# A change to a kernel

A Trainium2 kernel in raw Bass. Each change is traced through the code before it is run; then its result is given, and at the end why.

## The inputs

From the reference program:

~~~python
D_MODEL = 1024
BATCH = 1
SEQ = 512
DEPTH = 2
GRID_W = 64
CTX_LEN = 256
HEAD_DIM = 64
NA_HEADS = 6
NA_DIM = NA_HEADS * HEAD_DIM
NA_ROWS = 8
NA_COLS = 16
NA_QBLOCK = 16
NA_KSPAN = 32
HG_HEADS = 6
HG_DK = 64
HG_DV = 64
HG_DIM = HG_HEADS * HG_DV
HG_CHUNK = 64
CONV_DIM = 256
CONV_WIDTH = 3
MIX_DIM = NA_DIM + HG_DIM + CONV_DIM
N_EXPERTS = 16
EXPERT_DIM = 512
EC_CAPACITY_FACTOR = 2
ROPE_BASE = 10000.0
NORM_EPS = 1e-6
N_MOD = 6
N_A_LAYERS = DEPTH // 2
N_B_LAYERS = DEPTH - N_A_LAYERS
A_HEADS = D_MODEL // (2 * HEAD_DIM)
A_VDIM = 2 * HEAD_DIM
A_QK_WIDTH = A_HEADS * 2 * HEAD_DIM
A_V_WIDTH = A_HEADS * A_VDIM
B_HEADS = D_MODEL // HEAD_DIM
B_WIDTH = B_HEADS * HEAD_DIM
FFN_HIDDEN = 256 * ((8 * D_MODEL // 3 + 255) // 256)
BLOCK_Q = 128
NUM_BUCKETS = 32
MAX_DISTANCE = 128
N_MOD_2 = 9
EPS = 1e-6
_drawn_inputs = setup_inputs
def setup_inputs(seed=0):
    out = dict(first_inputs(seed))
    for name, value in second_inputs(seed + 1).items():
        if name != "x":
            out[name + "_2"] = value
    return out
def setup_inputs(seed=0):
    import zlib
    import numpy as np
    out = dict(_drawn_inputs(seed))
    spreads = {}
    factors = {'na_q_norm': 8.0,
     'na_k_norm': 8.0,
     'na_rpb': 6.395,
     'hg_norm': 3.269,
     'norm_g_2': 7.381,
     'a_lambda_2': 37.638,
     'a_subln_g_2': 25.517,
     'kv_ada_b_2': 7.976,
     'kv_norm_g_2': 8.0,
     'final_g_2': 8.079}
    for name, (base, spread) in spreads.items():
        noise = np.random.default_rng([zlib.crc32(name.encode()), seed]).standard_normal(out[name].shape)
        drawn = base * np.exp(spread * noise) if base else spread * noise
        out[name] = jnp.asarray(drawn.astype(out[name].dtype))
    for name, factor in factors.items():
        out[name] = (out[name] * factor).astype(out[name].dtype)
    return out
~~~

## The kernel

This version passes the check below. Parts that the changes do not touch are left out, as marked.

~~~python
from contextlib import ExitStack
import numpy as np
import concourse.bass as bass
from concourse import mybir
F32 = mybir.dt.float32
I32 = mybir.dt.int32
U32 = mybir.dt.uint32
F32R = mybir.dt.float32r
ALU = mybir.AluOpType
ACT = mybir.ActivationFunctionType
AX = mybir.AxisListType.X
P = 128
# ... lines 13 to 59 left out
def const_columns():
    at, col = {}, 0
    for name, n in [("ident", P), ("ones", P), ("blk", P), ("iota", NLAT), ("ctx0", 1),
# ... lines 63 to 66 left out
CCOL, N_CONST = const_columns()
def constants():
# ... lines 69 to 71 left out
    put("ident", np.eye(P, dtype=np.float32))
    put("ones", np.ones((P, P), np.float32))
# ... lines 74 to 134 left out
MOD_FIRST = {name: sum(n for _, n in MOD_FAMILIES[:i]) for i, (name, _) in enumerate(MOD_FAMILIES)}
N_SHIFT, N_SCALE = 8, 8
class Signal:
    def __init__(self, ctx, nc, name):
        self.sem = ctx.enter_context(nc.semaphore(name))
        self.count = 0
    def reserve(self, n):
        base = self.count
        self.count += n
        return base
def build(nc, wtile, wahead, wmod, wshift, conds, params, consts, rope, onehot, biases, x_in, out, dbg=None, dbg_name="X", upto=99, limit=10 ** 9):
    with ExitStack() as ctx:
# ... lines 147 to 169 left out
        psum = ctx.enter_context(nc.psum_tensor("psum", [P, 8 * 512], F32))
        bank = [psum[:, 512 * i:512 * i + 512] for i in range(8)]
# ... lines 172 to 191 left out
        probsT_ready, probsT_copied = sig("probsT_ready"), sig("probsT_copied")
# ... lines 193 to 243 left out
        cn = lambda name, a, b: con[:, CCOL[name] + a:CCOL[name] + b]
        ident = cn("ident", 0, P)
        ones = cn("ones", 0, P)
        blk = cn("blk", 0, P)
# ... lines 248 to 262 left out
        def stage(flowing=False, **programs):
            start = {e: s.count for e, s in done.items()}
# ... lines 265 to 275 left out
        def chain(eng, s, ins):
            ins.then_inc(s.sem, 1)
            s.reserve(1)
            eng.wait_ge(s.sem, s.count)
# ... lines 280 to 288 left out
        def _(sp):
# ... lines 290 to 312 left out
            def refill(i, count):
                for j in range(count):
# ... lines 315 to 328 left out
        def add_bias(eng, which, width, col, n, bias):
            for w in range(width):
# ... lines 331 to 333 left out
        class Modulation:
            def __init__(self, runs, buffers, crows, steps, ready=0):
                self.jobs = [(MOD_FIRST[name] + i, which, col + i, width) for name, first, n, which, col, width in runs for i in range(first, first + n)]
# ... lines 337 to 340 left out
            def fetch(self, eng):
                nb = len(self.buffers)
                for i, (tile, which, col, width) in enumerate(self.jobs):
# ... lines 344 to 346 left out
            def apply(self, eng, step):
                n, nb = len(self.jobs), len(self.buffers)
                for i, (tile, which, col, width) in enumerate(self.jobs):
                    if i * self.steps // n == step:
# ... lines 351 to 353 left out
                        crows = self.crows[0:2] if width == 2 else self.crows[-1:]
# ... lines 355 to 418 left out
        class LoadedSquares:
            banks, on_gpsimd = (6, 7), False
            def __init__(self):
                self.b_ready, self.b_sum = square_ready.reserve(KT), squares_summed.reserve(1)
                self.b_root = root_ready.count
# ... lines 424 to 433 left out
            def ten(self, eng):
# ... lines 435 to 441 left out
                nc.tensor.matmul(bank[5][:, 0:2], ones[0:DH, :], LAM[0][0:DH, :], start=True, stop=True).then_inc(rel_ready.sem, 1)
# ... lines 443 to 446 left out
                for a, b, w in token_parts(True):
                    mm = nc.tensor.matmul(bank[6 + w][:, 0:b - a], ones, Hv[:, 0, a:b], start=True, stop=True)
# ... lines 449 to 481 left out
        def inverse_root(eng, sums, out, n):
            for dst, src in sums:
                ins = nc.scalar.activation(dst, src, ACT.Ln, bias=cn("eps", 0, 1), scale=1.0 / n)
# ... lines 485 to 487 left out
        class Squares:
            def __init__(self, updated, with_ctx, buffers, banks=(6, 7), last=(1, 1), by_part=False, freed=None, moved=None, taken=0):
# ... lines 490 to 492 left out
                self.direct = [KT - last[w] for _, _, w in self.parts]
# ... lines 494 to 510 left out
            def early(self, eng, k):
                for _, _, w in self.parts:
                    self.one(eng, k, w)
            def one(self, eng, k, w):
                a, b, _ = self.parts[w]
# ... lines 516 to 536 left out
            def ten(self, eng):
                if self.freed is not None:
                    self.freed(eng)
                for a, b, w in self.parts:
                    out = bank[self.banks[w]][:, 0:b - a]
                    if self.direct[w]:
                        eng.wait_ge(square_added.sem, self.b_added + self.added[self.direct[w] - 1, w] + 1)
                        nc.tensor.matmul(out, ones, self.total[w], start=True, stop=False)
                    for k in range(self.direct[w], KT):
                        eng.wait_ge(square_ready.sem, self.b_ready + self.place[k, w] + 1)
                        mm = nc.tensor.matmul(out, ones, self.square(k, w), start=(k == 0), stop=(k == KT - 1))
# ... lines 548 to 612 left out
        def lines(T, at, n, width):
            return [T[:, at + i * width:at + (i + 1) * width] for i in range(n)]
# ... lines 615 to 657 left out
        def project(name, first, n, src, dest, with_ctx, scale=1.0, weights=None, normed=None, beside=None, form=None, loads=None, needs=None, inside=None, more=0, early=None):
# ... lines 659 to 664 left out
            split_high, split_low, passes, _ = weights or weight_parts(g0, n)
# ... lines 666 to 731 left out
        def project_rows(name, first, groups, width, src, dest, n_tok, weights, freed, beside=None, inside=None):
# ... lines 733 to 735 left out
            split_high, split_low, passes, _ = weights
            ob = lambda c, t: (n_tok * c + t) % 8
            before = lambda c, t: n_tok * c + t - 8
            def ten(eng):
# ... lines 740 to 745 left out
                for j in range(n):
                    c, q = divmod(j, 4)
                    for w_part, x_parts in passes(eng, first + j):
                        last = len(x_parts) == 1
                        for t in range(n_tok):
# ... lines 751 to 756 left out
                            for k in range(2):
                                for x in x_parts:
                                    mm = nc.tensor.matmul(bank[ob(c, t)][:, 0:width], src[1][x](2 * q + k, t * P, (t + 1) * P),
                                                          w_part[:, 512 * k:512 * k + width],
# ... lines 761 to 765 left out
            def sca(eng):
                for j in range(n):
# ... lines 768 to 773 left out
                    if j % 4 == 3:
                        eng.wait_ge(tile_used, g0 + j + 1)
                        for t in range(n_tok):
                            nc.scalar.copy(dest(j // 4, t), bank[ob(j // 4, t)][:, 0:width]).then_inc(act_freed.sem, 1)
# ... lines 778 to 792 left out
        def residual(name, src, gate, with_ctx, parts_at, squares, loaded_x=None, rows=None, begun=None):
# ... lines 794 to 798 left out
            split_high, split_low, passes, _ = weights
# ... lines 800 to 802 left out
            def ten(eng):
                for k in range(KT if rows else 0):
                    if k >= 4:
                        eng.wait_ge(tile_normed.sem, normed[1] + k - 3)
                    for t in range(4):
                        mm = nc.tensor.transpose(turned(k)[:, t * P:(t + 1) * P], rows[0](k, t), ident)
# ... lines 809 to 855 left out
        class InputTiles:
# ... lines 857 to 879 left out
            def sca(self, eng, j):
# ... lines 881 to 885 left out
                for a, b, w in self.items[i][2]:
                    ins = nc.scalar.activation(work[:, a:b], bank[4 + w][:, 0:b - a], ACT.Ln, bias=cn("eps", 0, 1), scale=1.0 / DH)
# ... lines 888 to 890 left out
            def squares(self, eng, j):
# ... lines 892 to 894 left out
                tile, _, parts = self.items[i]
# ... lines 896 to 972 left out
        def attention(units, S, ET, stats, sc_sets, odd_on_act=False, outputs=None, moves=None):
# ... lines 974 to 994 left out
            def ten(eng):
# ... lines 996 to 1005 left out
                def turn(u):
                    eng.wait_ge(exp_ready.sem, b_ex + u + 1)
                    for r, tiles in enumerate(rounds(u)):
# ... lines 1009 to 1011 left out
                        for t in tiles:
                            mm = nc.tensor.transpose(bank[tb[r % 2]][:, (t % 4) * P:(t % 4) * P + P], S[u % 2][:, t * P:(t + 1) * P], ident)
                        mm.then_inc(ready.sem, 1)
                def product(u):
# ... lines 1016 to 1021 left out
                    nt, w = units[u]["nk"] // P, units[u]["width"]
                    probs = lambda m, t: ET[u % 2][:, (m * nt + t) * P:(m * nt + t + 1) * P]
                    if turned[u]:
# ... lines 1025 to 1028 left out
                        for m in range(2):
                            mm = nc.tensor.matmul(ob(u)[64 * m:64 * m + 64, P:2 * P], sm(u)[:, m:m + 1].broadcast_to([P, DH]), ident, start=True, stop=True)
# ... lines 1031 to 1089 left out
            def vec(eng):
# ... lines 1091 to 1105 left out
                for u in range(n + 2):
# ... lines 1107 to 1118 left out
                    if u >= 2:
                        x = u - 2
                        w = units[x]["width"]
# ... lines 1122 to 1139 left out
        def neighbourhood(l):
            units = []
            for pair in range(NA_TILES):
                for j in range(NLAT // P):
# ... lines 1144 to 1151 left out
                    units.append(dict(
                        nk=NTOK, width=DH,
# ... lines 1154 to 1156 left out
                        pv=lambda m, t, pair=pair: VN[:, t, (2 * pair + m) * DH:(2 * pair + m + 1) * DH], out=None, dst=Hv[:, pair, j * P:(j + 1) * P]))
            return units
        def context_attention():
            units = []
            for pair in range(NA_TILES):
                for j in range(NCTX // P):
                    base = (T_Q + pair) * NTOK + NLAT + j * P
                    kbase = (T_K + pair) * NTOK + NLAT
                    units.append(dict(
                        nk=NCTX, width=DH,
                        qk=[(o, 0, NCTX, PB[64 * o:64 * o + 64, base:base + P], PB[64 * o:64 * o + 64, kbase:kbase + NCTX]) for o in range(2)],
                        pre=lambda eng, S, bs: nc.vector.tensor_scalar(S, two_banks(bs, NCTX), DH ** -0.5, None, ALU.mult), pre_a=None,
                        pv=lambda m, t, pair=pair: VN[:, NLAT // P + t, (2 * pair + m) * DH:(2 * pair + m + 1) * DH],
                        out=None, dst=Hv[:, pair, NLAT + j * P:NLAT + (j + 1) * P]))
            return units
        def recurrence(l, need_ctx, moved, reload, weights):
            KK = PB[:, 0:6 * NTOK]
            ZZ = PB[:, T_F * NTOK:(T_F + 6) * NTOK]
            one = cn("ones", 0, 1)
            lbcol = lambda c: lbc[:, c:c + 1]
            lbneg = lambda c: lbc[:, 6 + c:7 + c]
            NC = TT
            cells = [(d, i) for d in range(2) for i in range(3)]
            NCELL = len(cells)
            pieces = [(0, 4 * P, 6 * P), (0, 0, 4 * P)] + [(c, 0, NTOK) for c in range(1, NCELL)]
            NPIECE = len(pieces)
            of = lambda k: pieces[k][0]
            piece = lambda tile, k: tile[:, pieces[k][1]:pieces[k][2]]
            query = lambda k: piece(pt(T_HQ + cells[of(k)][1]), k)
            chunks = lambda k: range(pieces[k][1] // P, pieces[k][2] // P)
            kk = lambda c: KK[:, c * NTOK:(c + 1) * NTOK]
            zz = lambda c: ZZ[:, c * NTOK:(c + 1) * NTOK]
            lf = lambda c: X[:, (c % 2) * NTOK:(c % 2 + 1) * NTOK]
            carry = X[:, 2 * NTOK:3 * NTOK]
            WS = [[PB[:, 6 * NTOK:9 * NTOK]] + [PB[:, (9 + b) * NTOK:(10 + b) * NTOK] for b in range(3)],
                  [PB[:, N_PT * NTOK:(N_PT + 3) * NTOK]] + [H[:, KT * NTOK + b * NTOK:KT * NTOK + (b + 1) * NTOK] for b in range(2)] + [small[:, 0:NTOK]]]
            levels = lambda c: [WS[c % 2][0][:, n * NTOK:(n + 1) * NTOK] for n in range(3)]
            padded = lambda c: spare[:, (c % 2) * NTOK:(c % 2 + 1) * NTOK]
            qd, kd = (lambda c: WS[c % 2][1]), (lambda c: WS[c % 2][2])
            qs = lambda c: WS[c % 2][3] if cells[c][0] else zz(c)
            ks = lambda c: zz(c) if cells[c][0] else WS[c % 2][3]
            kT = [small[:, NTOK + b * P:NTOK + (b + 1) * P] for b in range(2)]
            state = [small[:, NTOK + 2 * P + b * DH:NTOK + 2 * P + (b + 1) * DH] for b in range(2)]
            sacc = [small[:, NTOK + 3 * P + b * 2 * P:NTOK + 3 * P + (b + 1) * 2 * P] for b in range(2)]
            decay = lambda d, i, c: modc[:, 144 + (3 * d + i) * TT + c:145 + (3 * d + i) * TT + c]
            halves = (64, 32, 16)
            by = lambda ap, n: ap.rearrange("p (c t) -> p c t", t=n)
            side = lambda ap, m, z: by(ap, 2 * halves[m])[:, :, z * halves[m]:(z + 1) * halves[m]]
            order = [[4, 5, 0, 1, 2, 3], [5, 4, 3, 2, 1, 0]]
            units = [(c, v, order[d][v], d, i) for c, (d, i) in enumerate(cells) for v in range(NC)]
            n = len(units)
            wanted = [need_ctx or ch < NLAT // P for _, _, ch, _, _ in units]
            leads = [v < NC - 1 for _, v, _, _, _ in units]
            upto_w = [sum(wanted[:u]) for u in range(n + 1)]
            upto_l = [sum(leads[:u]) for u in range(n + 1)]
            tok = lambda u: slice(units[u][2] * P, (units[u][2] + 1) * P)
            nw, nl = sum(wanted), sum(leads)
            b_gl, b_gw, b_gk, b_sc = (z.reserve(NPIECE) for z in (gate_log, gate_low, gate_key, scan_ready))
            b_gs = gate_sig.reserve(NPIECE)
            b_gb, b_gf = (z.reserve(NPIECE) for z in (gate_bound, gate_full)) if l else (0, 0)
            b_ex, b_de, b_ce = expo_ready.reserve(4 * NPIECE), decay_ready.reserve(5 * NPIECE), cell_ready.reserve(NPIECE)
            b_sr, b_bc, b_pr, b_or, b_oc = (z.reserve(nw) for z in (scores_ready, between_copied, probs_ready, out_ready, out_copied))
            b_kt, b_kc, b_su, b_st = (z.reserve(nl) for z in (probsT_ready, probsT_copied, sums_ready, state_ready))
            b_cl = between_cleared.reserve(2)
            heads = token_parts(need_ctx)
            b_hs, b_hm, b_hr, b_ht = head_squared.reserve(3), head_summed.reserve(3 * len(heads)), head_read.reserve(3 * len(heads)), head_root.reserve(3)
            last_tok = heads[-1][1]
            b_hd = head_scaled.reserve(3)
            normed = tile_high.reserve(KT), tile_normed.reserve(KT)
            order_k = [0, 1, 2, 6, 7, 3, 4, 5]
            head_work = lambda i, a, b: pt((15, 16, N_PT)[i], a, b)
            TILE_HIGH = {(5, 2): (0, 1), (5, 3): (2, 6), (5, 4): (7, 3)}
            TILE_LOW = {(5, 3): (0, 1), (5, 4): (2, 6), (5, 5): (7, 3)}
            HEAD_SQUARE = {(4, 2): 0, (5, 1): 1}
            HEAD_SUM = {(4, 4): (0, 0), (4, 5): (0, 1), (5, 2): (1, 0), (5, 3): (1, 1)}
            HEAD_APPLY = {(5, 0): 0}
            between = lambda u, o: bank[2 * (upto_w[u] % 2) + o][:, 0:P]
            within = lambda u, o: bank[2 * (upto_w[u] % 2) + o][:, P:2 * P]
            pair_of = lambda x, a: psum[:, 1024 * (x % 2):1024 * (x % 2) + 1024].rearrange("p (o t) -> p o t", o=2)[:, :, a:a + P]
            outb = lambda u: bank[5]
# ... lines 1237 to 1244 stand in the diff
                        eng.wait_ge(cell_ready.sem, b_ce + c + 2)
                    if wanted[u]:
                        x = upto_w[u]
                        if x >= 2:
                            eng.wait_ge(probs_ready.sem, b_pr + x - 1)
                        if d and x - nw // 2 in (0, 1):
                            eng.wait_ge(between_cleared.sem, b_cl + x - nw // 2 + 1)
                        t0 = ch * P
                        for m, half in enumerate(halves):
                            lv = levels(c)[m]
                            keys = padded(c) if m == 2 else lv
                            for base in range(0, P, 2 * half):
                                kb, qb = base + half * d, base + half * (1 - d)
                                row, rows = (kb, half) if m < 2 else (base, 2 * half)
                                for o in range(2):
                                    r = slice(64 * o, 64 * o + 64)
                                    nc.tensor.matmul(between(u, o)[row:row + rows, qb:qb + half], keys[r, t0 + row:t0 + row + rows],
                                                     lv[r, t0 + qb:t0 + qb + half], start=True, stop=True)
                    if leads[u]:
                        x = upto_l[u]
                        if x >= 1:
                            eng.wait_ge(probsT_copied.sem, b_kc + x)
                        nc.tensor.transpose(bank[4][:, 0:P], ks(c)[:, tok(u)], ident).then_inc(probsT_ready.sem, 1)
                    if wanted[u]:
                        for o in range(2):
                            r = slice(64 * o, 64 * o + 64)
                            mm = nc.tensor.matmul(within(u, o), kd(c)[r, tok(u)], qd(c)[r, tok(u)], start=True, stop=True)
                        mm.then_inc(scores_ready.sem, 1)
                def contribution(u):
                    if not leads[u]:
                        return
                    c, v, ch, d, i = units[u]
                    x = upto_l[u]
                    eng.wait_ge(probsT_copied.sem, b_kc + x + 1)
                    if x >= 1:
                        eng.wait_ge(state_ready.sem, b_st + x)
                    for o in range(2):
                        r = slice(64 * o, 64 * o + 64)
                        mm = nc.tensor.matmul(bank[6][r, 0:DH], keysT(u)[:, r], VI[:, ch, (2 * i + o) * DH:(2 * i + o + 1) * DH], start=True, stop=True)
                    mm.then_inc(sums_ready.sem, 1)
                def output(u):
                    if not wanted[u]:
                        return
                    c, v, ch, d, i = units[u]
                    x = upto_w[u]
                    if x >= 1:
                        eng.wait_ge(out_copied.sem, b_oc + x)
                    eng.wait_ge(probs_ready.sem, b_pr + x + 1)
                    if v:
                        eng.wait_ge(state_ready.sem, b_st + upto_l[u])
                    for o in range(2):
                        mm = nc.tensor.matmul(outb(u)[64 * o:64 * o + 64, 0:P], VI[:, ch, (2 * i + o) * DH:(2 * i + o + 1) * DH],
                                              acc(u)[:, o * P:(o + 1) * P], start=True, stop=(v == 0))
                    for o in range(2 if v else 0):
                        r = slice(64 * o, 64 * o + 64)
                        mm = nc.tensor.matmul(outb(u)[r, 0:P], state[v % 2][r, :], qs(c)[r, tok(u)], start=False, stop=True)
                    mm.then_inc(out_ready.sem, 1)
                scores(0)
                contribution(0)
                for u in range(n):
                    c, v = units[u][0:2]
                    if (c, v) in HEAD_SUM and HEAD_SUM[c, v][1] < len(heads):
# ... lines 1307 to 1314 stand in the diff
                    head_sum_in(eng, 2, x - 1)
            def head_sum_in(eng, i, w):
                x = len(heads) * i + w
                a, b, _ = heads[w]
                if w == 0:
                    eng.wait_ge(head_squared.sem, b_hs + i + 1)
                if x:
                    eng.wait_ge(head_read.sem, b_hr + x)
                nc.tensor.matmul(bank[7][:, 0:b - a], blk, head_work(i, a, b), start=True, stop=True).then_inc(head_summed.sem, 1)
            def sca(eng):
                def magnitude(k):
                    key, raw = piece(kk(of(k)), k), piece(zz(of(k)), k)
                    A(eng, nc.scalar.activation(key, raw, ACT.Abs))
                    nc.scalar.activation(key, key, ACT.Exp, scale=-1.0).then_inc(act_step.sem, 1)
                    act_step.reserve(1)
                    return act_step.count
                def logarithm(k, at):
                    key = piece(kk(of(k)), k)
                    eng.wait_ge(act_step.sem, at)
                    nc.scalar.activation(key, key, ACT.Ln, bias=one).then_inc(gate_log.sem, 1)
                def complement(k):
                    key, low = piece(kk(of(k)), k), piece(lf(of(k)), k)
                    eng.wait_ge(gate_key.sem, b_gk + k + 1)
                    if l:
                        nc.scalar.activation(low, low, ACT.Exp)
                    nc.scalar.activation(key, key, ACT.Exp, scale=-1.0).then_inc(gate_sig.sem, 1)
                def bounded(k):
                    low = piece(lf(of(k)), k)
                    eng.wait_ge(gate_bound.sem, b_gb + k + 1)
                    nc.scalar.activation(low, low, ACT.Ln).then_inc(gate_full.sem, 1)
                def level_decay(k, m):
                    c = of(k)
                    d = cells[c][0]
                    lv = piece(levels(c)[m], k)
                    wide = piece(padded(c), k) if m == 2 else lv
                    eng.wait_ge(expo_ready.sem, b_ex + 4 * k + m + 1)
                    nc.scalar.activation(side(lv, m, 1 - d), side(lv, m, 1 - d), ACT.Exp)
                    nc.scalar.activation(side(wide, m, d), side(lv, m, d), ACT.Exp, scale=-1.0).then_inc(decay_ready.sem, 1)
                def near_decay(k):
                    q, key = piece(qd(of(k)), k), piece(kd(of(k)), k)
                    eng.wait_ge(expo_ready.sem, b_ex + 4 * k + 4)
                    nc.scalar.activation(key, q, ACT.Exp, scale=-1.0)
                    nc.scalar.activation(q, q, ACT.Exp).then_inc(decay_ready.sem, 1)
                def far_decay(k):
                    c = of(k)
                    d = cells[c][0]
                    ends = slice(c * TT + chunks(k)[0], c * TT + chunks(k)[-1] + 1)
                    nc.scalar.activation(modc[:, 144 + ends.start:144 + ends.stop], coef[:, ends], ACT.Exp)
                    for t in chunks(k):
                        cols = slice(t * P, (t + 1) * P)
                        ins = nc.scalar.activation(WS[c % 2][3][:, cols], zz(c)[:, cols], ACT.Exp, bias=coef[:, c * TT + t:c * TT + t + 1], scale=1.0 if d else -1.0)
                    A(eng, ins)
                    scan = piece(zz(c), k)
                    nc.scalar.activation(scan, scan, ACT.Exp, scale=-1.0 if d else 1.0).then_inc(decay_ready.sem, 1)
                def keys(u):
                    if leads[u]:
                        x = upto_l[u]
                        eng.wait_ge(probsT_ready.sem, b_kt + x + 1)
                        if x >= 2:
                            eng.wait_ge(sums_ready.sem, b_su + x - 1)
                        nc.scalar.copy(keysT(u), bank[4][:, 0:P]).then_inc(probsT_copied.sem, 1)
                def copy_between(u):
                    if wanted[u]:
                        x = upto_w[u]
                        if x >= 2:
                            eng.wait_ge(out_ready.sem, b_or + x - 1)
                        eng.wait_ge(scores_ready.sem, b_sr + x + 1)
                        nc.scalar.copy(acc(u).rearrange("p (o t) -> p o t", o=2), pair_of(x, 0)).then_inc(between_copied.sem, 1)
                def take(u):
                    c, v, ch, d, i = units[u]
                    if wanted[u] and d == 0:
                        eng.wait_ge(out_ready.sem, b_or + upto_w[u] + 1)
                        nc.scalar.copy(Hv[:, 3 + i, tok(u)], outb(u)[:, 0:P]).then_inc(out_copied.sem, 1)
                def head_square(i):
                    eng.wait_ge(out_copied.sem, b_oc + upto_w[(4 + i) * NC])
                    nc.scalar.activation(head_work(i, 0, last_tok), Hv[:, 3 + i, 0:last_tok], ACT.Square).then_inc(head_squared.sem, 1)
                def head_log(i, w):
                    x = len(heads) * i + w
                    a, b, _ = heads[w]
                    eng.wait_ge(head_summed.sem, b_hm + x + 1)
                    nc.scalar.activation(head_work(i, a, b), bank[7][:, 0:b - a], ACT.Ln, bias=cn("eps", 0, 1), scale=1.0 / DH).then_inc(head_read.sem, 1)
# ... lines 1396 to 1419 left out
                for u in range(n):
                    c, v = units[u][0:2]
                    near, far, third = c + 1 < NCELL, c + 2 < NCELL, c + 3 < NCELL
# ... lines 1423 to 1470 left out
            def vec(eng):
# ... lines 1472 to 1528 left out
                def masked(u):
# ... lines 1530 to 1533 left out
                    mask = cn("masks", d * P, (d + 1) * P).bitcast(I32).unsqueeze(1).broadcast_to([P, 2, P])
# ... lines 1535 to 1587 left out
                for u in range(n):
                    c, v = units[u][0:2]
                    near, far = c + 1 < NCELL, c + 2 < NCELL
# ... lines 1591 to 1643 left out
        class Routing:
# ... lines 1645 to 1671 left out
            def ten(self, eng):
# ... lines 1673 to 1679 left out
                def token_rows(u):
# ... lines 1681 to 1683 left out
                    for k in range(4):
                        mm = nc.tensor.transpose(bank[self.tok_bank[u % 4]][:, k * P:(k + 1) * P], Hv[:, 4 * half + k, t * P:(t + 1) * P], ident)
# ... lines 1686 to 1689 left out
                for t in range(ntt):
                    mm = nc.tensor.matmul(bank[0][:, t * N_EXP:(t + 1) * N_EXP], self.by_expert[:, t * P:(t + 1) * P], cn("fold", 0, N_EXP), start=True, stop=True)
                mm.then_inc(logits_ready.sem, 1)
                eng.wait_ge(aff_ready.sem, self.b_af + 1)
                for t in range(ntt):
                    b, r = (1, 0) if t < NLAT // P else (4, CTX0)
                    mm = nc.tensor.matmul(bank[b][r:r + N_EXP, (t % 4) * P:(t % 4 + 1) * P], self.aff[:, t, :], ident, start=True, stop=True)
# ... lines 1697 to 1700 left out
                for z, src in enumerate((self.token, self.worth)):
                    cols = slice(z * N_EXP, (z + 1) * N_EXP)
                    mm = nc.tensor.matmul(bank[7][0:CAP_LAT, cols], src[0:N_EXP, :], ident[0:N_EXP, 0:N_EXP], start=True, stop=True)
                    if self.with_ctx:
                        mm = nc.tensor.matmul(bank[7][CAP_LAT:self.rows, cols], src[CTX0:CTX0 + N_EXP, 0:CAP_CTX], ident[CTX0:CTX0 + N_EXP, CTX0:CTX0 + N_EXP],
# ... lines 1706 to 1765 left out
        def experts(l, with_ctx, b_no):
# ... lines 1767 to 1785 left out
            AHEAD = 4
# ... lines 1787 to 1789 left out
            split_high, split_low, passes, _ = weight_parts(g0, n_tiles, lambda j: high[j % AHEAD], AHEAD)
# ... lines 1791 to 1806 left out
            def ten(eng):
                routing.ten(eng)
                def rows_turn(e):
                    eng.wait_ge(rows_in[e % 2].sem, b_in[e % 2] + 16 * (e // 2 + 1))
                    for h in range(2):
                        for k in range(4):
                            mm = nc.tensor.transpose(bank[h][:, k * ROWS:k * ROWS + M], XT[e % 2][0:M, (4 * h + k) * P:(4 * h + k + 1) * P], ident[0:M, 0:M])
# ... lines 1814 to 1825 left out
                def hidden_turn(e):
                    eng.wait_ge(hid_ready.sem, b_hi + e + 1)
                    for f in range(4):
                        mm = nc.tensor.transpose(bank[4][:, f * ROWS:f * ROWS + M], HID[0:M, f * P:(f + 1) * P], ident[0:M, 0:M])
# ... lines 1830 to 1925 left out
            def vec(eng):
# ... lines 1927 to 1932 left out
                def spread(g):
                    if g < PAIRS:
                        ins = nc.vector.tensor_scalar(SWL[:, g, :], cn("iota", 0, NLAT), row_lat[:, g:g + 1], None, ALU.is_equal)
                    else:
                        ins = nc.vector.tensor_scalar(SWC[:, g - PAIRS, :], cn("iota", 0, NCTX), row_ctx[:, g - PAIRS:g - PAIRS + 1], None, ALU.is_equal)
# ... lines 1938 to 1978 left out
        def latent_experts(l, with_ctx, b_no):
# ... lines 1980 to 2007 left out
            def ten(eng):
# ... lines 2009 to 2017 left out
                def rows_turn(e):
# ... lines 2019 to 2021 left out
                    for k in range(KT):
                        mm = nc.tensor.transpose(bank[0][:, k * M:(k + 1) * M], XT[e // 2 % 2][r, k * P:(k + 1) * P], ident[r, r])
# ... lines 2024 to 2036 left out
                def hidden_turn(e):
                    eng.wait_ge(hid_ready.sem, b_hi + e + 1)
                    for c in range(2):
                        mm = nc.tensor.transpose(bank[4][:, c * P:(c + 1) * P], hidden[:, c * P:(c + 1) * P], ident)
# ... lines 2041 to 2105 left out
            def vec(eng):
                routing.vec(eng)
                def spread(g):
                    nc.vector.tensor_scalar(one_hot[g % 2], cn("iota", 0, NLAT), row_lat[:, g:g + 1], None, ALU.is_equal).then_inc(spread_ready.sem, 1)
# ... lines 2110 to 2157 left out
        def swiglu(l, s, gate, weights, normed, squares, beside=None, freed=None):
# ... lines 2159 to 2162 left out
            split_high, split_low, passes, _ = weights
# ... lines 2164 to 2255 left out
        def differential(weights, normed, taken):
# ... lines 2257 to 2260 left out
            for h in range(A_HEADS):
                for j in range(4):
# ... lines 2263 to 2275 left out
                    units.append(dict(
                        nk=nk, width=P, pre=pre, pre_a=None, out=out,
# ... lines 2278 to 2299 left out
            def roots(eng, g):
                eng.wait_ge(out_scale.sem, b_sc + g + 1)
                nc.scalar.activation(col(2, g), col(2, g), ACT.Ln, bias=cn("eps12", 0, 1), scale=1.0 / P)
# ... lines 2303 to 2344 left out
        class Forget:
# ... lines 2346 to 2373 left out
            def logarithm(eng):
                eng.wait_ge(forget_taken.sem, 1)
                A(eng, nc.scalar.activation(Forget.t1, Forget.t1, ACT.Exp))
                nc.scalar.activation(Forget.t1, Forget.t1, ACT.Ln, bias=con[0:B_HEADS, CCOL["ones"]:CCOL["ones"] + 1]).then_inc(forget_log.sem, 1)
            def running(eng):
                eng.wait_ge(forget_log.sem, 1)
                V(eng, nc.vector.scalar_tensor_tensor(Forget.t1, Forget.z, 0.0, Forget.t1, ALU.min, ALU.subtract))
                V(eng, nc.vector.tensor_tensor_scan(Forget.t2, con[0:B_HEADS, CCOL["ones"]:CCOL["ones"] + 1].broadcast_to([B_HEADS, NLAT]), Forget.t1, 0.0, ALU.mult, ALU.add))
                nc.vector.tensor_scalar(Forget.z, Forget.t2, -1.0, None, ALU.mult).then_inc(forget_ready.sem, 1)
            def turn(eng):
                eng.wait_ge(forget_ready.sem, 1)
                for j in range(4):
                    mm = nc.tensor.transpose(bank[0][:, j * B_HEADS:(j + 1) * B_HEADS], Forget.t2[:, j * P:(j + 1) * P], ident[0:B_HEADS, 0:B_HEADS])
# ... lines 2387 to 2400 left out
        def forgetting(weights, normed, squares):
# ... lines 2402 to 2407 left out
            for pair in range(B_HEADS // 2):
                for j in range(4):
                    nk = (j + 1) * P
                    def pre(eng, S, bs, pair=pair, j=j, nk=nk):
# ... lines 2412 to 2418 left out
                        causal = cn("causal", 0, P).unsqueeze(1).broadcast_to([P, 2, P])
                        return nc.vector.tensor_tensor(S[:, :, nk - P:nk], S[:, :, nk - P:nk], causal, ALU.add)
                    units.append(dict(
                        nk=nk, width=DH, pre=pre, pre_a=None, out=None, dst=O4[:, pair, j * P:(j + 1) * P],
# ... lines 2423 to 2428 left out
        for l in range(DEPTH):
# ... lines 2430 to 2459 left out
            inside = InputTiles(l, need_ctx, mod_used.count)
# ... lines 2461 to 2478 left out
        if upto >= 20:
# ... lines 2480 to 2512 left out
            b_final = norm_ready.count
# ... lines 2514 to 2551 left out
def lay_out(inputs):
# ... lines 2553 to 2572 left out
    stream = np.concatenate([fam[name] for name, _ in PLAN])
    wmod = np.concatenate([fam[name] for name, _ in MOD_FAMILIES])
# ... lines 2575 to 2587 left out
    put("rel", np.concatenate([a["rel_bias_2"], np.ones((1, A_HEADS), np.float32)]))
# ... lines 2589 to 2605 left out
~~~

## The check

Each version is built for the chip and then run in the instruction-level simulator with its race detector on. The run must end, and the outputs must be finite and agree with the reference within bounds. A version can fail by a data race, a semaphore race, a deadlock, NaN or inf, wrong values, a read of memory that it has not written, or a refusal by the build. The simulator fills memory that was never written with NaN and refuses most reads of bytes that still belong to an earlier tile.

## Change 1, to the kernel above

~~~diff
--- before.py
+++ after.py
@@ -1237,8 +1237,13 @@
             acc = lambda u: sacc[upto_w[u] % 2]
             keysT = lambda u: kT[upto_l[u] % 2]
             def ten(eng):
+                def filler(count, width):
+                    for _ in range(count):
+                        nc.tensor.matmul(bank[4][:, P:P + width], ones, cn("ident", 0, width), start=True, stop=True)
                 def scores(u):
                     c, v, ch, d, i = units[u]
+                    if (c, v) in ((0, 0), (0, 2), (1, 0)):
+                        filler(12 if v == 0 and c == 0 else 9, 2 * P)
                     if (c, v) == (0, 0):
                         eng.wait_ge(cell_ready.sem, b_ce + 1)
                     if (c, v) == (0, 2) or c and v == 0:
@@ -1307,8 +1312,12 @@
                         head_sum_in(eng, *HEAD_SUM[c, v])
                     if u + 1 < n:
                         scores(u + 1)
+                    if c < NCELL - 1:
+                        filler(1, 2 * P)
                     output(u)
                     if u + 1 < n:
+                        if c < NCELL - 1:
+                            filler(1, P)
                         contribution(u + 1)
             def close(eng, x):
                 if 1 <= x < 1 + len(heads):
~~~

### Trace

1. Hunks.
- Hunk 1: adds `filler(count, width)`, TensorE matmuls into `bank[4][:, P:P + width]` from `ones` and `cn("ident", 0, width)`, `start=True, stop=True`, no increment. `scores(u)` calls it with width 256 before its waits: 12 times at (c, v) = (0, 0), 9 times at (0, 2) and (1, 0).
- Hunk 2: for c < 5, adds `filler(1, 2 * P)` after `scores(u + 1)` and `filler(1, P)` between `output(u)` and `contribution(u + 1)`. No semaphore or buffer is added.

2. Operands. `ones` is [128, 128] fp32. `const_columns` lists "ident" (P) then "ones" (P), so `cn("ident", 0, 256)` is columns 0 to 255 of `con`: ident and ones, both filled by `put`, finite and in bounds. The output is columns 128 to 383 of bank 4, bytes 512 to 1535, inside one 2 KiB bank and under 512 columns. SBUF in, fp32 PSUM out is legal for TensorE.

3. Does `start=True` break an accumulation? The Trainium skill, PSUM — Partial Sum Buffer, states that it clears the written-bits of the whole bank but not the data. The only printed bank 4 write in `recurrence` is the single transpose into `bank[4][:, 0:P]`. The open group in `output` is on bank 5. Columns 0 to 127 keep their data.

4. Who else touches bank 4? ScalarE's `keys(u)` runs `nc.scalar.copy(keysT(u), bank[4][:, 0:P]).then_inc(probsT_copied.sem, 1)` after `probsT_ready >= b_kt + x + 1`. The same page says two engines on one bank and quadrant at once collide, even on disjoint columns. Both accesses span 128 partitions, so each filler needs an order against this copy.

5. Indices. `order` rows have 6 entries, so NC = 6 and n = 36. `leads` is true for v = 0 to 4. `upto_l` is 0 to 5 for u = 0 to 5, 5 for u = 6, 6 for u = 7.

6. Start. `scores(0)` issues 12 fillers, then its waits, then the transpose with `probsT_ready` +1. That page states matmuls start and complete in program order, so `keys(0)` follows these fillers. Against an earlier stage's bank 4 readers (`InputTiles.sca` reads `bank[4 + w]`), the fillers now precede the `cell_ready` wait. The body of `stage` is left out, so this stays open. `contribution(0)` waits `probsT_copied >= b_kc + 1`: `keys(0)` is complete.

7. Trip u = 0. `scores(1)` has x = 1, waits `probsT_copied >= b_kc + 1`, transposes, and raises `probsT_ready` to b_kt + 2, which releases `keys(1)`. TensorE continues with the two `within` matmuls when `wanted[1]`, then `filler(1, 2 * P)` into bank 4 columns 128 to 383. Has TensorE waited for `keys(1)`, that is `probsT_copied >= b_kc + 2`? That wait stands in `contribution(1)`, which comes after both fillers of the trip. No wait lies between the transpose and the first filler. In the other direction, `keys(1)` waits only on the transpose's increment, issued before the filler; `sums_ready` applies from x >= 2 and names earlier contributions. ScalarE's read of bank 4 and this TensorE write are unordered.

8. Could ScalarE's program order close it? The ScalarE loop is left out. If `keys(1)` stood behind a wait on a later TensorE increment, such as `out_ready` in `take(0)`, the first filler would be ordered. The second filler comes after `output(0)`'s increment, and TensorE gives no further increment before `contribution(1)` waits for `keys(1)`. So `keys(1)` cannot be ordered after the second filler. It is ordered before only if `output(0)`'s wait (`probs_ready`) implies `keys(1)`, which needs `keys(1)` placed early, and that leaves the first filler unordered. One of the two is exposed under either placement.

9. Middle trips. At u = 1, `scores(2)` starts with 9 fillers after `contribution(1)` waited for b_kc + 2, so these are closed. The fillers after its transpose repeat step 7 with `keys(2)`. At u = 4, unit 5 does not lead, there is no transpose, and `contribution(4)` has covered `keys(4)`: both fillers are safe. At u = 5, the 9 leading fillers of `scores(6)` are safe, but the pair after the transpose (x = 5) is exposed to `keys(6)`.

10. Last trips. u = 29 (c = 4, v = 5) is the last with fillers, against `keys(30)`. For c = 5 none are issued.

11. Semaphores and values. No count or wait changes, so no deadlock or semaphore race arises. No printed line reads columns 128 to 383 of bank 4 in this stage, so values would hold apart from the collision.

12. Weighing. The build should accept the operands. The missing order between the hunk 2 fillers and `keys(u + 1)` on bank 4 exists on every schedule from trip u = 0 of the first layer. The unseen stage entry could only add an earlier race of the same kind. The remaining doubt is whether the detector reports disjoint columns of one bank. The forecast is a data race, a PSUM bank conflict on bank 4.

Verdict before the run: it fails with a data race (chance of passing: 9 in 100).

### Result

The version failed with a data race.

~~~text
PsumBankConflict: PSUM bank conflict (core 0): Activation READ(psum) and the earlier PE WRITE(psum) both use PSUM bank 4, partitions 0-31, and nothing orders them: the earlier instruction is PE instruction #2004 and engine Activation is only synchronized with PE instructions through #1998.
Prior Instruction I-3930 :  PE Matmult out=[dt.float32@psum_set+2176:[[4096, 128], [1, 128]]] in=[dt.float32@con_set:[[1299, 128], [1, 128]], dt.float32@con_set+128:[[1299, 128], [1, 128]]] start_tensor_calc=True stop_tensor_calc=True tile_size=(128, 128) tile_position=(0, 0) 
Current Instruction I-5051 : ACT TensorCopy wait:S[probsT_ready]>=32 out=[dt.float32@small_set+896:[[2048, 128], [1, 128]]] in=[dt.float32@psum_set+2048:[[4096, 128], [1, 128]]]  update:S[probsT_copied]++1
~~~

## Trying a fix

Steps 7 and 8 found this fault. The write at psum_set+2176, 128 wide (#2004), is hunk 2's `filler(1, P)`; the Activation read at psum_set+2048 is `keys(u + 1)`, released by the transpose likely numbered #1998. Step 9's exposed trips and step 10's last trip repeat it.

~~~diff
--- before.py
+++ after.py
@@ -1238,7 +1238,7 @@
             keysT = lambda u: kT[upto_l[u] % 2]
             def ten(eng):
-                def filler(count, width):
+                def filler(count, width, b=4):
                     for _ in range(count):
-                        nc.tensor.matmul(bank[4][:, P:P + width], ones, cn("ident", 0, width), start=True, stop=True)
+                        nc.tensor.matmul(bank[b][:, P:P + width], ones, cn("ident", 0, width), start=True, stop=True)
                 def scores(u):
                     c, v, ch, d, i = units[u]
@@ -1313,10 +1313,10 @@
                     if u + 1 < n:
                         scores(u + 1)
-                    if c < NCELL - 1:
-                        filler(1, 2 * P)
+                    if u + 1 < (NCELL - 1) * NC:
+                        filler(1, 2 * P, 7 if leads[u + 1] else 4)
                     output(u)
                     if u + 1 < n:
-                        if c < NCELL - 1:
-                            filler(1, P)
+                        if u + 1 < (NCELL - 1) * NC:
+                            filler(1, P, 7 if leads[u + 1] else 4)
                         contribution(u + 1)
             def close(eng, x):
~~~

While `keys(u + 1)` is pending, fillers use bank 7, which no printed line of the stage touches before `head_sum_in` at (4, 4). At v = 4 no transpose is pending, so bank 4 is safe, u = 28 included. Trip u = 29 has neither bank free and drops its pair. No wait or count is added. The risk is an earlier stage's bank 7 reader, likely ordered through `cell_ready`, or an unseen race of the leading fillers at a stage entry. Chance of passing: 84 in 100.

The patched version passed the check.

The run confirms that the move to bank 7, with bank 4 kept where unit u + 1 does not lead, closes the race; the patched version was not run on a chip. It cures the fault without a new wait. The order through `cell_ready` rests on left-out lines. It gives up the pair of trip u = 29. By the printed waits, bank 4 would do for that pair before `scores(30)`, since `keys(28)` is already waited for; that was not run.

## Why change 1 failed

The rule comes from the Trainium skill, PSUM — Partial Sum Buffer: two engines on one bank and quadrant at the same time collide even on disjoint columns; the run ends with status 1004 and the reader mostly gets wrong data. A chip would be harmed when the two overlap. Before the change, the one printed write to bank 4 in this stage, the transpose, was protected by `eng.wait_ge(probsT_copied.sem, b_kc + x)`.

The trace in hindsight. The forecast was right. Steps 4 and 7 decided it; step 8 showed that no ScalarE order covers both fillers. The message names the second filler of the trip as the earlier access, where step 7 had dwelt on the first. The doubt of step 12 is settled: the detector reports disjoint columns of one bank. Step 5 inferred NC = 6 from `order`, as TT is not printed. Steps 6 and 8 met left-out lines (`stage`, the ScalarE loop). The entry question of step 6 was not the reported pair, and the patched version, which leaves the leading fillers in bank 4, passed the check.

To carry over. When adding dummy matmuls, list every ScalarE or VectorE access to the target PSUM bank in the quadrants that the dummy writes, whatever its columns, and find what orders each against the dummy write. Columns that nobody uses are not free while another engine may access the same bank and quadrant.
